# A change to a kernel

A Trainium2 kernel in Tile. Each change is traced through the code before it is run; then its result is given, and at the end why.

## The inputs

From the reference program:

~~~python
D_MODEL = 1024
BATCH = 1
SEQ = 1024
DEPTH = 1
DEC_BATCH = 8
DEC_SEQ = 8
PAST_LEN = 8192
PAGE_SIZE = 128
SSD_EXPAND = 2
SSD_WIDTH = SSD_EXPAND * D_MODEL
SSD_HEAD_DIM = 64
SSD_HEADS = SSD_WIDTH // SSD_HEAD_DIM
SSD_GROUPS = 8
SSD_HEADS_PER_GROUP = SSD_HEADS // SSD_GROUPS
SSD_STATE = 128
SSD_CONV = 4
SSD_CHUNK = 128
SSD_CONV_DIM = SSD_WIDTH + 2 * SSD_GROUPS * SSD_STATE
S5_WIDTH = D_MODEL
S5_GROUP_SIZE = 16
S5_GROUPS = S5_WIDTH // S5_GROUP_SIZE
S5_STATE = 64
DT_MIN = 0.001
DT_MAX = 0.1
NORM_EPS = 1e-6
PROJ_SIZES = (SSD_WIDTH, SSD_CONV_DIM, SSD_HEADS, S5_WIDTH, S5_WIDTH, D_MODEL, D_MODEL)
PROJ_DIM = sum(PROJ_SIZES)
kernel_name = 'hybrid_ssd_s5_gated_decode_step'
_first_inputs = setup_inputs
_narrow_inputs = setup_inputs
~~~

The reference program's inputs, by name, type and shape:

~~~text
x_prompt: float32 [1, 1024, 1024]
x_sample: float32 [8, 8, 1024]
state_conv: float32 [1, 8, 3, 4096]
state_ssm: float32 [1, 8, 32, 64, 128]
state_s5_re: float32 [1, 8, 64, 64]
state_s5_im: float32 [1, 8, 64, 64]
norm_w: float32 [1, 1024]
w_in: float32 [1, 1024, 10272]
conv_w: float32 [1, 4, 4096]
conv_b: float32 [1, 4096]
dt_bias: float32 [1, 32]
A_log: float32 [1, 32]
D_ssd: float32 [1, 32]
ssd_norm_w: float32 [1, 2048]
w_down_ssd: float32 [1, 2048, 1024]
lam_re: float32 [1, 64, 64]
lam_im: float32 [1, 64, 64]
log_dt: float32 [1, 64]
B_re: float32 [1, 64, 64, 16]
B_im: float32 [1, 64, 64, 16]
C_re: float32 [1, 64, 16, 64]
C_im: float32 [1, 64, 16, 64]
D_s5: float32 [1, 1024]
w_glu: float32 [1, 1024, 1024]
b_glu: float32 [1, 1024]
w_down_s5: float32 [1, 1024, 1024]
w_out: float32 [1, 1024, 1024]
final_norm_w: float32 [1024]
~~~

## The kernel

This version passes the check below. Parts that the changes do not touch are left out, as marked.

~~~python
import math
from contextlib import ExitStack
from itertools import chain
import numpy as np
import concourse.bacc as bacc
import concourse.bass as bass
import concourse.tile as tile
from concourse import mybir
from concourse.bass_utils import run_bass_kernel_spmd
F32 = mybir.dt.float32
F32R = mybir.dt.float32r
I32 = mybir.dt.int32
AF = mybir.ActivationFunctionType
ALU = mybir.AluOpType
MUL, ADD, SUB, MAX, MIN = ALU.mult, ALU.add, ALU.subtract, ALU.max, ALU.min
P = 128
TOK = 1088
BLOCKS = ((0, 512), (512, 288), (800, 288))
HALF, QTR = 544, 272
RAW, SQ = 4, 7
RATE_S5 = 1.57
BEFORE = (0, 0, 0, 0, 0, 0, 1, 1, 1, 1, 1, 1, 1, 1, 1, 1, 1, 1)
BESIDE = (2, 1, 1, 1, 2, 1, 1, 2, 1, 1, 3, 1, 2, 1, 1, 0, 2, 1)
AFTER = (2, 1, 2, 2, 1, 2, 2, 1, 2, 2, 1, 2, 3, 0, 0)
WARM = 8
EPS = 1e-6
NOSYNC = mybir.DependencyInfo(mybir.DependencyClass.NoSync, mybir.DependencyReason.DATA)
NEG = -1e30
STORES = {2: ((0, 2), (2, 4), (4, 6), (6, 8)), 5: ((0, 1), (5, 6), (1, 3), (6, 7), (3, 5), (7, 8))}
W_GLU, W_DS5, W_DSSD, W_OUT = 80, 88, 96, 112
C_ID, C_TRI, C_NEG, C_STRI, C_SNEG, C_SBLK, C_EYE, C_ONE, C_R4, C_S3, C_S4 = 0, 128, 256, 384, 448, 512, 576, 592, 720, 724, 728
NCONST = 760
K_NW, K_CW, K_CB, K_SNW, K_BG, K_DS, K_D5, K_DTB, K_AL, K_FW = 0, 8, 136, 168, 184, 192, 208, 216, 248, 280
NPACK = 288
class Ordered:
    def __init__(self, tc, engine):
        self.tc, self.engine, self.last, self.filler = tc, engine, None, None
        self.every, self.count = 1, 0
    def __getattr__(self, name):
        f = getattr(self.engine, name)
        def call(*args, **kw):
            ins = f(*args, **kw).ins
            if self.last is not None:
                self.tc.add_manual_dep(ins, self.last.name, NOSYNC, reason="order")
            self.last = ins
            self.count += 1
            if self.filler and self.count % self.every == 0:
                filler, self.filler = self.filler, None
                next(filler, None)
                self.filler = filler
        return call
class Kernel:
    def __init__(self, ctx, tc, a):
        self.ctx, self.tc, self.a, self.nc = ctx, tc, a, tc.nc
        self.n = 0
        self.pe = Ordered(tc, tc.nc.tensor)
        self.sync0 = Ordered(tc, tc.nc.sync)
        self.side = []
        self.credit = 0.0
        self.sums = self.s0 = None
    def pool(self, name, side=None, **kw):
        p = self.tc.tile_pool(name=name, bufs=1, side=side, reuse_waits="tile", **kw)
        return p
    def name(self, s):
        self.n += 1
        return f"{s}_{self.n}"
    def t(self, pool, shape, tag, bufs=1, dt=F32):
        return pool.tile(shape, dt, tag=tag, bufs=bufs, name=self.name(tag))
    def mm(self, *args, **kw):
        self.pe.matmul(*args, **kw)
    def tr(self, *args):
        self.pe.transpose(*args)
    def psum(self, tag):
        bufs = {"d": 3, "t": 2, "y": 2, "s": 1}[tag]
        return self.pp.tile([P, 512], F32, tag=tag, bufs=bufs, name=self.name("ps" + tag))
    def rsqrt_steps(self, pool, v, shape, tag, V):
        y = self.t(pool, shape, tag + "y")
        w = self.t(pool, shape, tag + "w")
        V.tensor_scalar(y.bitcast(I32), v.bitcast(I32), 1, None, op0=ALU.logical_shift_right)
        yield y
        V.tensor_scalar(y.bitcast(I32), y.bitcast(I32), -1, 0x5F3759DF, op0=MUL, op1=ADD)
        yield y
        V.tensor_scalar(v, v, -0.5, None, op0=MUL)
        yield y
        for _ in range(3):
            V.tensor_tensor(w, v, y, op=MUL)
            yield y
            V.tensor_tensor(w, w, y, op=MUL)
            yield y
            V.scalar_tensor_tensor(y, w, 1.5, y, op0=ADD, op1=MUL)
            yield y
    def rsqrt(self, pool, v, shape, tag, V=None):
        for y in self.rsqrt_steps(pool, v, shape, tag, V or self.nc.vector):
            pass
        return y
    def weights(self, idx, sync=None, S=None, V=None, cut=0):
        nc = self.nc
        raw = self.t(self.wp, [P, 8, P], "raw", 2)
        hi = self.t(self.wp, [P, 8, P], "whi", 2, F32R)
        lo = self.t(self.wp, [P, 8, P], "wlo", 2, F32R)
        (sync or nc.sync).dma_start(raw, self.a["wt"][idx])
        if S is None:
            for part in (slice(0, cut), slice(cut, 8)) if cut else (slice(0, 8),):
                self.split([x[:, part] for x in (hi, lo, raw)], nc.scalar, nc.vector)
        return hi, lo, raw
    @staticmethod
    def split(w, S, V):
        hi, lo, raw = w
        S.copy(hi, raw)
        V.tensor_tensor(lo, raw, hi.bitcast(F32), op=SUB)
    def dense(self, idx, xh, xl, evac, blocks=BLOCKS, w=None, mid=None):
        wh, wl, _ = w or self.weights(idx)
        n = 8
        for bi, (b0, nb) in enumerate(blocks):
            ps = self.psum("d")
            for k in range(n):
                if mid and k == 4:
                    mid()
                for j, (l, m) in enumerate(((wh, xh), (wl, xh), (wh, xl))):
                    self.mm(ps[:, :nb], l[:, k], m[k][:, b0:b0 + nb],
                            start=k == 0 and j == 0, stop=k == n - 1 and j == 2)
            evac(bi, b0, nb, ps[:, :nb])
            yield nb * len(blocks) / TOK if len(blocks) > 1 else 1
    def drive(self, main, rate=0.0):
        for part in main:
            self.credit += next(rate, 1) if hasattr(rate, "__next__") else rate * (part or 1)
            while self.credit >= 1:
                self.credit -= 1
                self.stage()
    def stage(self):
        while self.side:
            try:
                next(self.side[0])
                return True
            except StopIteration:
                self.side.pop(0)
        return False
    def flush(self):
        while self.stage():
            pass
        self.credit = 0.0
    def cmul_steps(self, E, tmp, shape, ore, oim, ar, ai, br, bi, tag="cm"):
        for o, x, y, op in ((ore, br, bi, SUB), (oim, bi, br, ADD)):
            t1 = self.t(tmp, shape, tag + "1")
            t2 = self.t(tmp, shape, tag + "2")
            E.tensor_tensor(t1, ar, x, op=MUL)
            yield
            E.tensor_tensor(t2, ai, y, op=MUL)
            yield
            E.tensor_tensor(o, t1, t2, op=op)
            yield
    def cmul(self, *args, **kw):
        for _ in self.cmul_steps(*args, **kw):
            pass
    def setup(self):
# ... lines 156 to 160 left out
        self.dp = ctx.enter_context(self.tc.tile_pool(name="dram", bufs=1, space=bass.MemoryType.DRAM))
        self.cn = self.t(self.cp, [P, NCONST], "cn")
        self.pk = self.t(self.cp, [P, NPACK], "pk")
# ... lines 164 to 167 left out
        self.ones = cn[:, C_ONE:C_ONE + P]
        self.d = {}
        for nm, sh in (("cs", [32, TOK]), ("yz", [16, P, TOK]), ("ssq", [8, TOK]), ("rs", [8, TOK]),
                       ("dt", [P, TOK]), ("sz5", [8, P, TOK]), ("ta", [8, P, TOK]), ("tb", [8, P, TOK]), ("mb", [8, P, TOK])):
            self.d[nm] = [self.dp.tile(sh[1:], F32, tag=f"{nm}{i}", name=f"d_{nm}{i}") for i in range(sh[0])] \
                if len(sh) == 3 else self.dp.tile(sh, F32, tag=nm, name=f"d_{nm}")
    def zt(self):
        return self.t(self.sg, [P, 512], "zt", 3)
    def norm_in(self, tiles, dst, V, params):
        nc, a, pk = self.nc, self.a, self.pk
        S, G = Ordered(self.tc, nc.scalar), Ordered(self.tc, nc.gpsimd)
# ... lines 179 to 181 left out
        ws, bank, raw = {}, {}, {}
        W = HALF // 4
        nw = lambda k: pk[:, K_NW + k:K_NW + k + 1]
        sl = lambda h: slice(HALF * h, HALF * h + HALF)
        part = lambda h, b: slice(HALF * h + QTR * b, HALF * h + QTR * b + QTR)
        def weight(j, cuts=(0, 8)):
            ws[j] = [self.t(self.wp, [P, 8, P], tag, 2, dt) for tag, dt in (("whi", F32R), ("wlo", F32R), ("raw", F32))]
            for k in zip(cuts, cuts[1:]):
                sync.dma_start(ws[j][2][:, slice(*k)], a["wt"][tiles[j]][:, slice(*k)])
                yield
        def weight_split(j, k0, k1):
            wh, wl, wr = (x[:, k0:k1] for x in ws[j])
            S.copy(wh, wr)
            V.tensor_tensor(wl, wr, wh.bitcast(F32), op=SUB)
        def product(j, h, k):
            wh, wl, _ = ws[j]
            for b in range(2):
                if k == 0:
                    bank[j, h, b] = self.psum("tdyddtyd"[4 * h + 2 * (j % 2) + b])
                for i, (l, m) in enumerate(((wh, self.hh), (wl, self.hh), (wh, self.hl))):
                    self.mm(bank[j, h, b][:, :QTR], l[:, k], m[k][:, part(h, b)], start=k + i == 0, stop=k == 7 and i == 2)
# ... lines 203 to 221 left out
        def some(g, n):
            for _ in range(n):
                next(g, None)
        with ExitStack() as st:
# ... lines 226 to 234 left out
            rsb = self.t(p0, [P, TOK], "rsb")
            def load(h, k):
                xr[h, k] = self.t(p0, [P, HALF], "x", 16)
                sync.dma_start(xr[h, k], a["xt"][:, k, sl(h)])
            def split_hi(k, h):
                S.activation(self.hh[k][:, sl(h)], xr[h, k], AF.Copy, scale=nw(k))
            def split_lo(k, h):
                V.scalar_tensor_tensor(self.hl[k][:, sl(h)], xr[h, k], nw(k), self.hh[k][:, sl(h)].bitcast(F32), op0=MUL, op1=SUB)
            def square(k, h):
                sq[h, k] = self.t(p0, [P, HALF], "sq", SQ)
                S.activation(sq[h, k], xr[h, k], AF.Square)
            def add(h, ks):
                acc[h] = acc[h] or self.psum("s")
                for k in ks:
                    for j in range(4):
                        self.mm(acc[h][32 * j:32 * j + 32, :W], on, sq[h, k][:, W * j:W * j + W], start=k == 0, stop=k == 7)
            def norms(h):
                v = self.t(p0, [P, W], "v")
                V.tensor_scalar(v, acc[h][:, :W], 1.0 / 1024, EPS, op0=MUL, op1=ADD)
                rs = self.rsqrt(p0, v, [P, W], "r", V)
                half[h] = self.t(p0, [P, 4, W], "sq", SQ)
                V.tensor_tensor(half[h], rs.unsqueeze(1).to_broadcast([P, 4, W]),
                                self.cn[:, C_R4:C_R4 + 4].unsqueeze(2).to_broadcast([P, 4, W]), op=MUL)
            def spread(h, b):
                ps = self.psum("s")
                self.mm(ps[:, :QTR], self.ones, half[h][:, 2 * b:2 * b + 2].rearrange("p j w -> p (j w)"), start=True, stop=True)
                S.copy(rsb[:, part(h, b)], ps[:, :QTR])
            def steps(h, b, tag):
                ps = self.psum(tag)[:, :QTR]
                for k in range(8):
                    j = k % 4
                    self.mm(ps[32 * j:32 * j + 32], wd[:, k], xr[h, k][:, QTR * b:QTR * b + QTR], start=k < 4, stop=k > 3)
                o = self.zt()[:, :QTR]
                V.tensor_tensor(o, ps, rsb[:, part(h, b)], op=MUL)
                sync.dma_start(self.d["dt"][:, part(h, b)], o)
# ... lines 270 to 282 left out
            def gate(z, th, out):
                V.scalar_tensor_tensor(z, th, 1.0, z, op0=ADD, op1=MUL)
                sync.dma_start(out, z)
            def finish(h):
                def scale(k):
                    V.tensor_tensor(xr[h, k], xr[h, k], rsb[:, sl(h)], op=MUL)
                scale(0)
                scale(1)
                for k in range(8):
                    if k < 6:
                        scale(k + 2)
                    split_hi(k, h)
                    split_lo(k, h)
                    yield
# ... lines 297 to 333 left out
            A = pair(0, 0, 4)
# ... lines 335 to 344 left out
            A = pair(0, 1, 4)
# ... lines 346 to 369 left out
            A = pair(2, 0, 4)
# ... lines 371 to 382 left out
            A = pair(2, 1, 4)
# ... lines 384 to 401 left out
        V.filler = None
# ... lines 403 to 405 left out
    def decays(self, p):
        nc, pk, cn = self.nc, self.pk, self.cn
        V, S = nc.vector, nc.scalar
        W = 288
# ... lines 410 to 416 left out
        ps = self.psum("t")
# ... lines 418 to 429 left out
        S.activation(e, e, AF.Exp, scale=-1.0)
        V.tensor_scalar(s, e, 2.0, None, op0=ADD)
        V.reciprocal(s, s)
        V.tensor_tensor(s, s, e, op=MUL)
        V.tensor_tensor(s2, s, s, op=MUL)
# ... lines 435 to 437 left out
        V.scalar_tensor_tensor(q, q, 1.0, s, op0=ADD, op1=MUL)
        V.tensor_scalar(v, v, 0.0, None, op0=MAX)
        V.scalar_tensor_tensor(dt, q, 2.0, v, op0=MUL, op1=ADD)
# ... lines 441 to 446 left out
        for _ in range(7):
            yield
        row = self.t(p, [32, 1115], "xc", 8)[:, :TOK]
        for c0 in (0, 4):
# ... lines 451 to 455 left out
        ps = self.psum("s")
# ... lines 457 to 459 left out
        ps = self.psum("t")
# ... lines 461 to 486 left out
    def conv_tile(self, p, idx, mt, out):
        nc = self.nc
        V, S, G = nc.vector, nc.scalar, nc.gpsimd
# ... lines 490 to 493 left out
        def evac(bi, b0, nb, ps):
            if bi < 2:
                S.copy(xp[:, 3 + b0:3 + b0 + nb], ps)
            else:
                S.copy(xp[:, 3 + b0:1027], ps[:, :224])
                S.copy(sv[:, :, 3:11], ps[:, 224:].rearrange("p (b t) -> p b t", t=8))
                G.tensor_copy(self.cso[:, mt, 0], xp[:, 1024:1027])
                G.tensor_copy(self.cso[:, mt, 1:9], sv[:, :, 8:11])
                xc = self.t(p, [P, 1115], "xc", 8)
                cw = lambda j: self.cwh[:, mt * 4 + j:mt * 4 + j + 1]
                W = 1112
                S.activation(xc[:, :W], xp[:, 3:], AF.Identity, bias=self.cwh[:, 128 + mt:129 + mt], scale=cw(3))
                for j in (2, 1, 0):
                    V.scalar_tensor_tensor(xc[:, :W], xp[:, j:j + W], cw(j), xc[:, :W], op0=MUL, op1=ADD)
                S.activation(xp[:, :W], xc[:, :W], AF.Tanh)
                V.scalar_tensor_tensor(xc[:, :W], xp[:, :W], 1.0, xc[:, :W], op0=ADD, op1=MUL)
                out.append(xc)
        yield from self.dense(idx, self.hh, self.hl, evac)
    def gate_tile(self, p, idx, out):
        nc = self.nc
        sz = self.t(p, [P, TOK], "sz", 3)
        out.append(sz)
        def evac(bi, b0, nb, ps):
            th = self.zt()
            nc.scalar.activation(th[:, :nb], ps, AF.Tanh, scale=0.5)
            nc.vector.scalar_tensor_tensor(sz[:, b0:b0 + nb], th[:, :nb], 1.0, ps, op0=ADD, op1=MUL)
        yield from self.dense(idx, self.hh, self.hl, evac)
    def silu_evac(self, dst, b0, ps, sync=None):
        nc, nb = self.nc, ps.shape[1]
        th = self.zt()
        nc.scalar.activation(th[:, :nb], ps, AF.Tanh, scale=0.5)
        nc.vector.scalar_tensor_tensor(th[:, :nb], th[:, :nb], 1.0, ps, op0=ADD, op1=MUL)
        (sync or nc.sync).dma_start(dst[:, b0:b0 + nb], th[:, :nb])
    def silu_out(self, idx, dst, cut=0):
        w = self.weights(idx, cut=cut)
        yield from self.dense(idx, self.hh, self.hl, lambda bi, b0, nb, ps: self.silu_evac(dst, b0, ps), w=w)
    def tanh_out(self, idx, dst):
        nc = self.nc
        def evac(bi, b0, nb, ps):
            th = self.zt()
            nc.scalar.activation(th[:, :nb], ps, AF.Tanh, scale=0.5)
            nc.sync.dma_start(dst[:, b0:b0 + nb], th[:, :nb])
        yield from self.dense(idx, self.hh, self.hl, evac)
    def ssd(self, p, g, xcs, szs):
        nc, a = self.nc, self.a
        V, S, G = nc.vector, nc.scalar, nc.gpsimd
        x0, x1, Bc, Cc = xcs
        def load(g):
            s0 = self.t(p, [P, 8, 256], "s0")
            nc.sync.dma_start(s0, a["s0"][g])
            return s0
# ... lines 545 to 549 left out
        def prepare(c):
            smp = c == 8
            L = 64 if smp else P
# ... lines 553 to 606 left out
        def earlier():
            C = chunk[8][3][3]
# ... lines 609 to 651 left out
        def round_(r):
            bx, x3 = chunk[8][-1][r]
            for tag, b in ((("s", 0), ("t", 2)), (("y", 0), ("y", 2)))[r]:
                sp = self.psum(tag)
                for j in range(2):
                    self.mm(sp[:, 256 * j:256 * j + 256], bx[:, b + j], x3, start=True, stop=True)
                sv = s0[:, 4 * r + b:4 * r + b + 2].rearrange("p b q -> p (b q)")
                V.tensor_tensor(sv, sv, sp, op=ADD)
# ... lines 660 to 688 left out
        def sums():
            ps = self.psum("s")
            for j in range(4):
                for q in range(n):
                    self.mm(ps[32 * j:32 * j + 32, :272], self.ones[:, :32], xcs[q][:, 272 * j:272 * j + 272], start=q == 0, stop=q == n - 1)
            r = self.zt()[:, :272]
            S.copy(r, ps[:, :272])
            for j in range(4):
                nc.sync.dma_start(self.d["ssq"][g:g + 1, 272 * j:272 * j + 272], r[32 * j:32 * j + 1])
        self.sums = sums
    def s5_params(self, p, px, V):
        nc, a = self.nc, self.a
        G = nc.gpsimd
# ... lines 702 to 747 left out
        step, _ = yield from exp(x, 32, "ex1", False)
# ... lines 749 to 758 left out
        c1 = 6.28125
        c2 = float(np.float32(np.floor((two_pi - c1) * 2 ** 22) / 2 ** 22))
        c3 = float(np.float32(two_pi - c1 - c2))
        def reduce(x):
            n = tm("rn", 32)
            V.tensor_scalar(n, x, 1.0 / two_pi, 12582912.0, op0=MUL, op1=ADD)
            yield
            V.tensor_scalar(n, n, 12582912.0, None, op0=SUB)
            yield
            for c in (c1, c2, c3):
                V.scalar_tensor_tensor(x, n, -c, x, op0=MUL, op1=ADD)
                yield
# ... lines 771 to 775 left out
        V.tensor_scalar(h, ang, 0.5, None, op0=MUL)
        yield
        V.tensor_tensor(h2, h, h, op=MUL)
# ... lines 779 to 784 left out
        V.scalar_tensor_tensor(sn, sn, 1.0, h, op0=ADD, op1=MUL)
# ... lines 786 to 792 left out
        V.scalar_tensor_tensor(sin, cs, 1.0, sn, op0=ADD, op1=MUL)
        yield
        V.tensor_scalar(sin, sin, 2.0, None, op0=MUL)
# ... lines 796 to 798 left out
        V.tensor_scalar(cos, cm1, 1.0, None, op0=ADD)
        yield
        a_re, a_im = tm("a_re"), tm("a_im")
        V.tensor_tensor(a_re, mag, cos, op=MUL)
        yield
        V.tensor_tensor(a_im, mag, sin, op=MUL)
# ... lines 805 to 811 left out
        V.tensor_tensor(den, lr, lr, op=MUL)
        yield
        V.tensor_tensor(t2, li, li, op=MUL)
        yield
        V.tensor_tensor(den, den, t2, op=ADD)
# ... lines 817 to 868 left out
    def u_tile(self, p, i):
        nc = self.nc
        S = nc.scalar
        ub = self.t(p, [P, 8, 136], "ub", 1)
        def evac(bi, b0, nb, ps):
            npr = min(nb, 1024 - b0)
            S.copy(ub[:, :, 8 + b0 // 8:8 + (b0 + npr) // 8], ps[:, :npr].rearrange("p (c j) -> p j c", j=8))
            if npr < nb:
                S.copy(ub[:, :, 0:8], ps[:, npr:].rearrange("p (c j) -> p j c", j=8))
                nc.sync.dma_start(self.ud[i].rearrange("(j k) g c -> (k g) j c", j=8), ub)
        yield from self.dense(48 + i, self.hh, self.hl, evac)
    def s5(self, p):
        nc, a = self.nc, self.a
        V, S, G = nc.vector, nc.scalar, nc.gpsimd
        B = [dict() for _ in range(9)]
        def kernels(i):
# ... lines 885 to 887 left out
            gd = self.dp.tile([P, 240], F32, tag=f"gd{i}", name=f"d_gd{i}")
# ... lines 889 to 891 left out
            CA = self.t(p, [P, 2, 4, 9, 16], "CA", 3)
# ... lines 893 to 929 left out
        def inputs(i):
            b = B[i]
            ps4 = slice(4 * i, 4 * i + 4)
            U = b["U"] = self.t(p, [P, 8, 136], "U", 2)
# ... lines 934 to 993 left out
        def run(g, n=99):
            for _, _ in zip(range(n), g):
                yield
# ... lines 997 to 1000 left out
        for i in range(9):
            if i < 8:
# ... lines 1003 to 1006 left out
                yield
                yield from run(inp, 2)
                for _ in inp:
                    pass
                yield
            if i:
                yield from outputs(i - 1)
            if i < 7:
                yield from run(ker[i + 1])
        nc.sync.dma_start(a["s5o"], self.fin)
    def gelu_tile(self, p, i):
        nc = self.nc
        V, S = nc.vector, nc.scalar
        yl = self.t(p, [P, 8, 136], "yl", 2)
        nc.sync.dma_start(yl, self.yd[i].rearrange("(i k) g c -> (k g) i c", i=8))
        yg = self.t(p, [P, TOK], "yg", 2)
        S.activation(yg[:, :1024].rearrange("p (c j) -> p j c", j=8), yl[:, :, 8:], AF.Gelu_apprx_tanh)
        S.activation(yg[:, 1024:].rearrange("p (c j) -> p j c", j=8), yl[:, :, :8], AF.Gelu_apprx_tanh)
        S.copy(self.yh[i], yg)
        V.tensor_tensor(self.yl[i], yg, self.yh[i].bitcast(F32), op=SUB)
    def glu(self, p, gh, gl):
        nc, pk = self.nc, self.pk
        V, S, G = nc.vector, nc.scalar, nc.gpsimd
        bh = self.t(p, [P, 8], "bh")
        V.tensor_scalar(bh, pk[:, K_BG:K_BG + 8], 0.5, None, op0=MUL)
        for m in range(8):
            sz = self.t(p, [P, TOK], "sz", 2)
            nc.sync.dma_start(sz, self.d["sz5"][m])
            y = self.t(p, [P, TOK], "y", 1)
            G.tensor_tensor(y, self.yh[m].bitcast(F32), self.yl[m].bitcast(F32), op=ADD)
            G.tensor_tensor(sz, sz, y, op=MUL)
            def evac(bi, b0, nb, ps):
                sl = slice(b0, b0 + nb)
                t = self.zt()[:, :nb]
                S.activation(t, ps, AF.Tanh, scale=0.5, bias=bh[:, m:m + 1])
                V.scalar_tensor_tensor(t, t, 1.0, sz[:, sl], op0=ADD, op1=MUL)
                S.activation(gh[m][:, sl], t, AF.Copy, scale=0.25)
                V.scalar_tensor_tensor(gl[m][:, sl], t, 0.25, gh[m][:, sl].bitcast(F32), op0=MUL, op1=SUB)
            yield from self.dense(W_GLU + m, self.yh, self.yl, evac)
    def down_s5(self, gh, gl):
        nc = self.nc
        for m in range(8):
            def evac(bi, b0, nb, ps):
                sl = slice(b0, b0 + nb)
                tb = self.zt()[:, :nb]
                nc.sync.dma_start(tb, self.d["tb"][m][:, sl])
                nc.vector.scalar_tensor_tensor(tb, tb, 1.0, ps, op0=ADD, op1=MUL)
                nc.sync.dma_start(self.d["mb"][m][:, sl], tb)
            yield from self.dense(W_DS5 + m, gh, gl, evac)
    def group_norms(self, p):
        nc = self.nc
        V = nc.vector
        v = self.t(p, [P, 68], "gv")
        flat = lambda d: d.rearrange("g t -> (g t)").rearrange("(p c) -> p c", c=68)
        nc.sync.dma_start(v, flat(self.d["ssq"]))
        V.tensor_scalar(v, v, 1.0 / 256, EPS, op0=MUL, op1=ADD)
        r = self.rsqrt(p, v, [P, 68], "gn")
        nc.sync.dma_start(flat(self.d["rs"]), r)
    def yn_block(self, p, t0, hs, ls):
        nc = self.nc
        V, S = nc.vector, nc.scalar
        for k in range(16):
            if k % 2 == 0:
                rb = self.t(p, [P, HALF], "rb", 2)
                nc.sync.dma_start(rb, self.d["rs"][k // 2:k // 2 + 1, t0:t0 + HALF].partition_broadcast(P).rearrange("p o t -> p (o t)"))
            yz = self.t(p, [P, HALF], "yz", 3)
            nc.sync.dma_start(yz, self.d["yz"][k][:, t0:t0 + HALF])
            V.scalar_tensor_tensor(yz, yz, self.pk[:, K_SNW + k:K_SNW + k + 1], rb, op0=MUL, op1=MUL)
            h, l = self.t(p, [P, HALF], "ynh", 16, F32R), self.t(p, [P, HALF], "ynl", 16, F32R)
            S.copy(h, yz)
            V.tensor_tensor(l, yz, h.bitcast(F32), op=SUB)
            hs.append(h)
            ls.append(l)
            yield
    def down_ssd(self, p, t0, yn, mh, ml):
        nc = self.nc
        V, S = nc.vector, nc.scalar
        for m in range(8):
            ta, mb = self.t(p, [P, HALF], "ta", 2), self.t(p, [P, HALF], "mb", 2)
            nc.sync.dma_start(ta, self.d["ta"][m][:, t0:t0 + HALF])
            nc.sync.dma_start(mb, self.d["mb"][m][:, t0:t0 + HALF])
            ps = [self.psum("d") for _ in range(2)]
            for half in range(2):
                wh, wl, _ = self.weights(W_DSSD + 2 * m + half)
                for q in range(2):
                    qs = slice(QTR * q, QTR * q + QTR)
                    for k in range(8):
                        yh, yl = (c[8 * half + k][:, qs] for c in yn)
                        for j, (l, r) in enumerate(((wh, yh), (wl, yh), (wh, yl))):
                            self.mm(ps[q][:, :QTR], l[:, k], r, start=half + k + j == 0, stop=half == 1 and k == 7 and j == 2)
                    if half == 1:
                        V.scalar_tensor_tensor(ta[:, qs], ta[:, qs], 1.0, ps[q][:, :QTR], op0=ADD, op1=MUL)
                        V.tensor_tensor(ta[:, qs], ta[:, qs], mb[:, qs], op=ADD)
                        S.activation(mh[m][:, qs], ta[:, qs], AF.Copy, scale=0.5)
                        V.scalar_tensor_tensor(ml[m][:, qs], ta[:, qs], 0.5, mh[m][:, qs].bitcast(F32), op0=MUL, op1=SUB)
                    yield
    def out_proj(self, p, t0, mh, ml, last):
        nc, a = self.nc, self.a
        V, S, G = nc.vector, nc.scalar, nc.gpsimd
        xo = [self.t(p, [P, 8, QTR], "xo", 2) for _ in range(2)]
        for q in range(2):
            nc.sync.dma_start(xo[q], a["xt"][:, :, t0 + QTR * q:t0 + QTR * q + QTR])
        acc, rp = [None, None], {}
        total = [self.t(p, [P, QTR], "fs", 2) for _ in range(2)]
        W = QTR // 4
        todo = []
        sync = Ordered(self.tc, nc.sync)
        if last:
            V, S = Ordered(self.tc, V), Ordered(self.tc, S)
        def add(q, sqs):
            acc[q] = self.psum("y")
            for sq in sqs:
                for j in range(4):
                    self.mm(acc[q][32 * j:32 * j + 32, :W], self.ones[:, :32], sq[:, W * j:W * j + W],
                            start=sq is sqs[0], stop=sq is sqs[-1])
        def norm(q):
            v = self.t(p, [P, W], "fv", 2)
            V.tensor_scalar(v, acc[q][:, :W], 1.0 / 1024, EPS, op0=MUL, op1=ADD)
            for rs in self.rsqrt_steps(p, v, [P, W], "fr", V):
                yield
            ex[q] = self.t(p, [P, 4, W], "fx", 2)
            V.tensor_tensor(ex[q], rs.unsqueeze(1).to_broadcast([P, 4, W]),
                            self.cn[:, C_R4:C_R4 + 4].unsqueeze(2).to_broadcast([P, 4, W]), op=MUL)
        def spread(q):
            rp[q] = self.psum("t")
            self.mm(rp[q][:, :QTR], self.ones, ex[q].rearrange("p j w -> p (j w)"), start=True, stop=True)
        def result(q, n):
            rc = self.zt()
            if n > 2:
                S.copy(rc[:, :QTR], rp[q][:, :QTR])
            for i in range(n):
                o = xo[q][:, i]
                V.scalar_tensor_tensor(o, o, self.pk[:, K_FW + i:K_FW + i + 1], rp[q][:, :QTR], op0=MUL, op1=MUL)
            if n == 2:
                S.copy(rc[:, :QTR], rp[q][:, :QTR])
            for i in range(n, 8):
                o = xo[q][:, i]
                G.tensor_scalar(o, o, self.pk[:, K_FW + i:K_FW + i + 1], 1.0, op0=MUL, op1=MUL)
                G.tensor_tensor(o, o, rc[:, :QTR], op=MUL)
            for i in STORES[n]:
                sync.dma_start(a["y"][:, slice(*i), t0 + QTR * q:t0 + QTR * q + QTR], xo[q][:, slice(*i)])
        ws, ex, first = {}, {}, []
        order = [(m, q) for m in range(8) for q in range(2)]
        if last:
            order[12:] = [(6, 0), (7, 0), (6, 1), (7, 1)]
        for m, q in order:
            if m not in ws:
                ws[m] = self.weights(W_OUT + m)
            def evac(_, b0, nb, ps):
                o = xo[q][:, m]
                V.tensor_tensor(o, o, ps, op=ADD)
                for _ in chain(*first):
                    pass
                sq = total[q] if m == 0 else self.zt()
                S.activation(sq[:, :nb], o, AF.Square)
                if 0 < m < 7:
                    G.tensor_tensor(total[q], total[q], sq[:, :nb], op=ADD)
                if todo:
                    add(*todo.pop())
                if m == 7:
                    todo.append((q, (total[q], sq)))
            def mid():
                add(*todo.pop())
                first.append(norm(0))
                for _ in zip(range(5), first[0]):
                    pass
            yield from self.dense(None, mh, ml, evac, blocks=((QTR * q, QTR),), w=ws[m], mid=mid if last and (m, q) == (6, 1) else None)
        def end():
            if last:
                spread(0)
                result(0, 2)
            add(*todo.pop())
            for q in (1,) if last else (0, 1):
                for _ in norm(q):
                    pass
                yield
                spread(q)
                result(q, 5)
        self.ending = end()
    def build(self):
        nc, a = self.nc, self.a
        self.setup()
        right, left = ExitStack(), ExitStack()
        self.hp = right.enter_context(self.pool("hT", side="right"))
        self.ud = [self.dp.tile([P, 8, 136], F32, tag=f"ud{i}", name=f"d_ud{i}") for i in range(8)]
        self.yd = [self.dp.tile([P, 8, 136], F32, tag=f"yd{i}", name=f"d_yd{i}") for i in range(8)]
        p = left.enter_context(self.pool("s5", side="left"))
        V = Ordered(self.tc, nc.vector)
        with ExitStack() as sx:
            params = self.s5_params(p, sx.enter_context(self.pool("s5x", side="left")), V)
            start = self.norm_in([56 + m for m in range(6)], self.d["sz5"], V, params)
            next(start)
# ... lines 1199 to 1203 left out
        py = left.enter_context(self.pool("s5y", side="left"))
# ... lines 1205 to 1223 left out
        self.side = [dec]
# ... lines 1225 to 1241 left out
        self.yh = [self.t(p, [P, TOK], f"yh{k}", dt=F32R) for k in range(8)]
        self.yl = [self.t(p, [P, TOK], f"yl{k}", dt=F32R) for k in range(8)]
        with ExitStack() as st:
# ... lines 1245 to 1247 left out
            for m in range(5, 8):
                self.drive(self.tanh_out(72 + m, self.d["tb"][m]))
        right.close()
        pg = right.enter_context(self.pool("y5g", side="right"))
        gh = [self.t(pg, [P, TOK], f"gh{k}", dt=F32R) for k in range(8)]
        gl = [self.t(pg, [P, TOK], f"gl{k}", dt=F32R) for k in range(8)]
        with ExitStack() as st:
            self.drive(self.glu(st.enter_context(self.pool("glu", side="left")), gh, gl))
        left.close()
        p = left.enter_context(self.pool("yn", side="left"))
        self.group_norms(p)
        yn = [], []
        self.side = [self.yn_block(p, 0, *yn)]
        self.drive(self.down_s5(gh, gl), 0.75)
        self.flush()
        right.close()
        pr = right.enter_context(self.pool("out", side="right"))
        for b in range(2):
            mh = [self.t(pr, [P, HALF], f"mh{k}", dt=F32R) for k in range(8)]
            ml = [self.t(pr, [P, HALF], f"ml{k}", dt=F32R) for k in range(8)]
            self.drive(self.down_ssd(pr, HALF * b, yn, mh, ml), 0.34)
            self.flush()
            if b == 0:
                yn = [], []
                self.side = [self.yn_block(p, HALF, *yn)]
            self.drive(self.out_proj(pr, HALF * b, mh, ml, b == 1), 1.1 * (b == 0))
            self.flush()
            self.side = [self.ending]
        self.flush()
        right.close()
# ... lines 1278 to 1297 left out
_PERM = (np.arange(8)[:, None, None] * 128 + np.arange(8)[None, None, :] * 16 + np.arange(16)[None, :, None]).reshape(-1)
def _tiles(w):
    K, M = w.shape
    return w.reshape(K // P, P, M // P, P).transpose(2, 1, 0, 3)
def _pairs(v):
    r = v.reshape((32, 2) + v.shape[1:])
    return np.ascontiguousarray(r.transpose((1, 2, 0) + tuple(range(3, r.ndim))).reshape((P, 32) + v.shape[2:]))
# ... lines 1305 to 1311 left out
        for c0 in (2048 + 256 * g, 2048 + 256 * g + 128, 4096 + 128 * g, 5120 + 128 * g, 256 * g, 256 * g + 128):
# ... lines 1313 to 1321 left out
    pk = np.zeros((P, NPACK), np.float32)
# ... lines 1323 to 1341 left out
    xt = x.T.reshape(8, P, TOK).transpose(1, 0, 2)
    return {"wt": wt, "wdt": wdt, "xt": xt, "cn": _consts(), "pk": pk, "cst": cst, "s0": s0,
            "s5p": s5p, "s5b": s5b, "s5c": s5c, "s5s": s5s}
_OUTS = {"y": (P, 8, TOK), "conv": (P, 32, 9, 3), "ssm_p": (8, P, 256), "ssm_s": (8, P, 8, 256), "s5o": (P, 2, 32, 9)}
def host_out(r):
    y = np.asarray(r["y"]).transpose(2, 1, 0).reshape(TOK, 1024)
    cv = np.asarray(r["conv"]).transpose(2, 3, 1, 0).reshape(9, 3, 4096)
    sp = np.asarray(r["ssm_p"]).transpose(0, 2, 1).reshape(1, 1, 32, 64, P)
    ss = np.asarray(r["ssm_s"]).transpose(2, 0, 3, 1).reshape(1, 8, 32, 64, P)
    s5 = np.asarray(r["s5o"]).reshape(2, 64, 2, 32, 9).transpose(2, 4, 3, 0, 1).reshape(2, 9, 64, 64)
    c = np.ascontiguousarray
    return (c(y[:1024].reshape(1, 1024, 1024)), c(y[1024:].reshape(8, 8, 1024)), c(cv[:1][None]), c(sp),
            c(s5[0, 8:][None]), c(s5[1, 8:][None]), c(cv[1:][None]), c(ss), c(s5[0, :8][None]), c(s5[1, :8][None]))
def build(tc, nc, a, **kw):
    with ExitStack() as ctx:
        Kernel(ctx, tc, a).build(**kw)
def kernel(**inputs):
    arrays = {k: np.ascontiguousarray(v) for k, v in host_in(**inputs).items()}
    nc = bacc.Bacc("TRN2", target_bir_lowering=False, num_devices=1)
    a = {k: nc.dram_tensor(k, v.shape, mybir.dt.from_np(v.dtype), kind="ExternalInput").ap() for k, v in arrays.items()}
    for k, s in _OUTS.items():
        a[k] = nc.dram_tensor(k, s, F32, kind="ExternalOutput").ap()
    with tile.TileContext(nc) as tc:
        build(tc, nc, a)
    r = run_bass_kernel_spmd(nc, [arrays], core_ids=[0])
    return host_out(r.results[0])
~~~

## The check

Each version is built for the chip and then run in the instruction-level simulator with its race detector on. The run must end, and the outputs must be finite and agree with the reference within bounds. A version can fail by a data race, a semaphore race, a deadlock, NaN or inf, wrong values, a read of memory that it has not written, or a refusal by the build. The simulator fills memory that was never written with NaN and refuses most reads of bytes that still belong to an earlier tile. Tile gives a tile its slot at its first write; tiles of one tag take their slots in the order in which the code first writes them, while other ready work may be reordered; a deadlock over slots is found when the kernel is built.

## Change 1, to the kernel above

~~~diff
--- before.py
+++ after.py
@@ -18,6 +18,7 @@
 BLOCKS = ((0, 512), (512, 288), (800, 288))
 HALF, QTR = 544, 272
 RAW, SQ = 4, 7
+PARTS = (((0, 512),), ((512, 288), (800, 288)))
 RATE_S5 = 1.57
 BEFORE = (0, 0, 0, 0, 0, 0, 1, 1, 1, 1, 1, 1, 1, 1, 1, 1, 1, 1)
 BESIDE = (2, 1, 1, 1, 2, 1, 1, 2, 1, 1, 3, 1, 2, 1, 1, 0, 2, 1)
@@ -26,7 +27,6 @@
 EPS = 1e-6
 NOSYNC = mybir.DependencyInfo(mybir.DependencyClass.NoSync, mybir.DependencyReason.DATA)
 NEG = -1e30
-STORES = {2: ((0, 2), (2, 4), (4, 6), (6, 8)), 5: ((0, 1), (5, 6), (1, 3), (6, 7), (3, 5), (7, 8))}
 W_GLU, W_DS5, W_DSSD, W_OUT = 80, 88, 96, 112
 C_ID, C_TRI, C_NEG, C_STRI, C_SNEG, C_SBLK, C_EYE, C_ONE, C_R4, C_S3, C_S4 = 0, 128, 256, 384, 448, 512, 576, 592, 720, 724, 728
 NCONST = 760
@@ -73,24 +73,20 @@
     def psum(self, tag):
         bufs = {"d": 3, "t": 2, "y": 2, "s": 1}[tag]
         return self.pp.tile([P, 512], F32, tag=tag, bufs=bufs, name=self.name("ps" + tag))
-    def rsqrt_steps(self, pool, v, shape, tag, V):
-        y = self.t(pool, shape, tag + "y")
-        w = self.t(pool, shape, tag + "w")
-        V.tensor_scalar(y.bitcast(I32), v.bitcast(I32), 1, None, op0=ALU.logical_shift_right)
-        yield y
-        V.tensor_scalar(y.bitcast(I32), y.bitcast(I32), -1, 0x5F3759DF, op0=MUL, op1=ADD)
-        yield y
+    def rsqrt_steps(self, v, y, w, V):
+        V.tensor_scalar(y, v, -0.5, None, op0=ALU.pow)
+        yield
         V.tensor_scalar(v, v, -0.5, None, op0=MUL)
-        yield y
-        for _ in range(3):
-            V.tensor_tensor(w, v, y, op=MUL)
-            yield y
-            V.tensor_tensor(w, w, y, op=MUL)
-            yield y
-            V.scalar_tensor_tensor(y, w, 1.5, y, op0=ADD, op1=MUL)
-            yield y
+        yield
+        V.tensor_tensor(w, v, y, op=MUL)
+        yield
+        V.tensor_tensor(w, w, y, op=MUL)
+        yield
+        V.scalar_tensor_tensor(y, w, 1.5, y, op0=ADD, op1=MUL)
+        yield
     def rsqrt(self, pool, v, shape, tag, V=None):
-        for y in self.rsqrt_steps(pool, v, shape, tag, V or self.nc.vector):
+        y, w = self.t(pool, shape, tag + "y"), self.t(pool, shape, tag + "w")
+        for _ in self.rsqrt_steps(v, y, w, V or self.nc.vector):
             pass
         return y
     def weights(self, idx, sync=None, S=None, V=None, cut=0):
@@ -114,8 +110,8 @@
         for bi, (b0, nb) in enumerate(blocks):
             ps = self.psum("d")
             for k in range(n):
-                if mid and k == 4:
-                    mid()
+                if mid and k == mid[0]:
+                    mid[1]()
                 for j, (l, m) in enumerate(((wh, xh), (wl, xh), (wh, xl))):
                     self.mm(ps[:, :nb], l[:, k], m[k][:, b0:b0 + nb],
                             start=k == 0 and j == 0, stop=k == n - 1 and j == 2)
@@ -1020,9 +1016,11 @@
         yl = self.t(p, [P, 8, 136], "yl", 2)
         nc.sync.dma_start(yl, self.yd[i].rearrange("(i k) g c -> (k g) i c", i=8))
         yg = self.t(p, [P, TOK], "yg", 2)
-        S.activation(yg[:, :1024].rearrange("p (c j) -> p j c", j=8), yl[:, :, 8:], AF.Gelu_apprx_tanh)
+        yv = yg[:, :1024].rearrange("p (c j) -> p j c", j=8)
+        for j in (0, 4):
+            S.activation(yv[:, j:j + 4], yl[:, j:j + 4, 8:], AF.Gelu_apprx_tanh)
         S.activation(yg[:, 1024:].rearrange("p (c j) -> p j c", j=8), yl[:, :, :8], AF.Gelu_apprx_tanh)
-        S.copy(self.yh[i], yg)
+        V.tensor_copy(self.yh[i], yg)
         V.tensor_tensor(self.yl[i], yg, self.yh[i].bitcast(F32), op=SUB)
     def glu(self, p, gh, gl):
         nc, pk = self.nc, self.pk
@@ -1043,15 +1041,20 @@
                 S.activation(gh[m][:, sl], t, AF.Copy, scale=0.25)
                 V.scalar_tensor_tensor(gl[m][:, sl], t, 0.25, gh[m][:, sl].bitcast(F32), op0=MUL, op1=SUB)
             yield from self.dense(W_GLU + m, self.yh, self.yl, evac)
-    def down_s5(self, gh, gl):
+    def down_s5(self, p, gh, gl):
         nc = self.nc
+        tbs = []
+        def load(m):
+            tbs.append(self.t(p, [P, TOK], "tb", 2))
+            nc.sync.dma_start(tbs[m], self.d["tb"][m])
+        load(0)
         for m in range(8):
+            if m < 7:
+                load(m + 1)
             def evac(bi, b0, nb, ps):
-                sl = slice(b0, b0 + nb)
-                tb = self.zt()[:, :nb]
-                nc.sync.dma_start(tb, self.d["tb"][m][:, sl])
+                tb = tbs[m][:, b0:b0 + nb]
                 nc.vector.scalar_tensor_tensor(tb, tb, 1.0, ps, op0=ADD, op1=MUL)
-                nc.sync.dma_start(self.d["mb"][m][:, sl], tb)
+                nc.sync.dma_start(self.d["mb"][m][:, b0:b0 + nb], tb)
             yield from self.dense(W_DS5 + m, gh, gl, evac)
     def group_norms(self, p):
         nc = self.nc
@@ -1062,53 +1065,61 @@
         V.tensor_scalar(v, v, 1.0 / 256, EPS, op0=MUL, op1=ADD)
         r = self.rsqrt(p, v, [P, 68], "gn")
         nc.sync.dma_start(flat(self.d["rs"]), r)
-    def yn_block(self, p, t0, hs, ls):
+    def yn_block(self, p, blocks, hs, ls):
         nc = self.nc
         V, S = nc.vector, nc.scalar
+        t0, n = blocks[0][0], sum(nb for _, nb in blocks)
         for k in range(16):
             if k % 2 == 0:
-                rb = self.t(p, [P, HALF], "rb", 2)
-                nc.sync.dma_start(rb, self.d["rs"][k // 2:k // 2 + 1, t0:t0 + HALF].partition_broadcast(P).rearrange("p o t -> p (o t)"))
-            yz = self.t(p, [P, HALF], "yz", 3)
-            nc.sync.dma_start(yz, self.d["yz"][k][:, t0:t0 + HALF])
+                rb = self.t(p, [P, n], "rb", 2)
+                nc.sync.dma_start(rb, self.d["rs"][k // 2:k // 2 + 1, t0:t0 + n].partition_broadcast(P).rearrange("p o t -> p (o t)"))
+            yz = self.t(p, [P, n], "yz", 3)
+            nc.sync.dma_start(yz, self.d["yz"][k][:, t0:t0 + n])
             V.scalar_tensor_tensor(yz, yz, self.pk[:, K_SNW + k:K_SNW + k + 1], rb, op0=MUL, op1=MUL)
-            h, l = self.t(p, [P, HALF], "ynh", 16, F32R), self.t(p, [P, HALF], "ynl", 16, F32R)
+            h, l = self.t(p, [P, n], "ynh", 16, F32R), self.t(p, [P, n], "ynl", 16, F32R)
             S.copy(h, yz)
             V.tensor_tensor(l, yz, h.bitcast(F32), op=SUB)
             hs.append(h)
             ls.append(l)
             yield
-    def down_ssd(self, p, t0, yn, mh, ml):
+    def down_ssd(self, p, blocks, yn, mh, ml):
         nc = self.nc
         V, S = nc.vector, nc.scalar
+        t0, n = blocks[0][0], sum(nb for _, nb in blocks)
         for m in range(8):
-            ta, mb = self.t(p, [P, HALF], "ta", 2), self.t(p, [P, HALF], "mb", 2)
-            nc.sync.dma_start(ta, self.d["ta"][m][:, t0:t0 + HALF])
-            nc.sync.dma_start(mb, self.d["mb"][m][:, t0:t0 + HALF])
-            ps = [self.psum("d") for _ in range(2)]
+            ta, mb = self.t(p, [P, n], "ta", 2), self.t(p, [P, n], "mb", 2)
+            nc.sync.dma_start(ta, self.d["ta"][m][:, t0:t0 + n])
+            nc.sync.dma_start(mb, self.d["mb"][m][:, t0:t0 + n])
+            ps = [self.psum("d") for _ in blocks]
             for half in range(2):
                 wh, wl, _ = self.weights(W_DSSD + 2 * m + half)
-                for q in range(2):
-                    qs = slice(QTR * q, QTR * q + QTR)
+                for q, (b0, nb) in enumerate(blocks):
+                    qs = slice(b0 - t0, b0 - t0 + nb)
                     for k in range(8):
                         yh, yl = (c[8 * half + k][:, qs] for c in yn)
                         for j, (l, r) in enumerate(((wh, yh), (wl, yh), (wh, yl))):
-                            self.mm(ps[q][:, :QTR], l[:, k], r, start=half + k + j == 0, stop=half == 1 and k == 7 and j == 2)
+                            self.mm(ps[q][:, :nb], l[:, k], r, start=half + k + j == 0, stop=half == 1 and k == 7 and j == 2)
                     if half == 1:
-                        V.scalar_tensor_tensor(ta[:, qs], ta[:, qs], 1.0, ps[q][:, :QTR], op0=ADD, op1=MUL)
+                        V.scalar_tensor_tensor(ta[:, qs], ta[:, qs], 1.0, ps[q][:, :nb], op0=ADD, op1=MUL)
                         V.tensor_tensor(ta[:, qs], ta[:, qs], mb[:, qs], op=ADD)
                         S.activation(mh[m][:, qs], ta[:, qs], AF.Copy, scale=0.5)
                         V.scalar_tensor_tensor(ml[m][:, qs], ta[:, qs], 0.5, mh[m][:, qs].bitcast(F32), op0=MUL, op1=SUB)
                     yield
-    def out_proj(self, p, t0, mh, ml, last):
+    def out_proj(self, p, blocks, mh, ml, last):
         nc, a = self.nc, self.a
         V, S, G = nc.vector, nc.scalar, nc.gpsimd
-        xo = [self.t(p, [P, 8, QTR], "xo", 2) for _ in range(2)]
-        for q in range(2):
-            nc.sync.dma_start(xo[q], a["xt"][:, :, t0 + QTR * q:t0 + QTR * q + QTR])
+        t0, nb = blocks[0]
+        n = 4 * len(blocks)
+        xo = [self.t(p, [P, n, nb], "xo", 2) for _ in range(2)]
+        for i in range(2):
+            if n == 4:
+                nc.sync.dma_start(xo[i], a["xt"][:, 4 * i:4 * i + 4, t0:t0 + nb])
+            else:
+                nc.sync.dma_start(xo[i], a["xt"][:, :, t0 + nb * i:t0 + nb * i + nb])
+        of = lambda q, m: xo[m // 4][:, m % 4] if n == 4 else xo[q][:, m]
         acc, rp = [None, None], {}
-        total = [self.t(p, [P, QTR], "fs", 2) for _ in range(2)]
-        W = QTR // 4
+        total = [self.t(p, [P, nb], "fs", 2) for _ in blocks]
+        W = nb // 4
         todo = []
         sync = Ordered(self.tc, nc.sync)
         if last:
@@ -1120,45 +1131,52 @@
                     self.mm(acc[q][32 * j:32 * j + 32, :W], self.ones[:, :32], sq[:, W * j:W * j + W],
                             start=sq is sqs[0], stop=sq is sqs[-1])
         def norm(q):
-            v = self.t(p, [P, W], "fv", 2)
+            ps = self.psum("s")
+            v, y, w = (ps[:, P * j:P * j + W] for j in range(3))
             V.tensor_scalar(v, acc[q][:, :W], 1.0 / 1024, EPS, op0=MUL, op1=ADD)
-            for rs in self.rsqrt_steps(p, v, [P, W], "fr", V):
-                yield
+            yield from self.rsqrt_steps(v, y, w, V)
             ex[q] = self.t(p, [P, 4, W], "fx", 2)
-            V.tensor_tensor(ex[q], rs.unsqueeze(1).to_broadcast([P, 4, W]),
+            V.tensor_tensor(ex[q], y.unsqueeze(1).to_broadcast([P, 4, W]),
                             self.cn[:, C_R4:C_R4 + 4].unsqueeze(2).to_broadcast([P, 4, W]), op=MUL)
         def spread(q):
             rp[q] = self.psum("t")
-            self.mm(rp[q][:, :QTR], self.ones, ex[q].rearrange("p j w -> p (j w)"), start=True, stop=True)
-        def result(q, n):
-            rc = self.zt()
-            if n > 2:
-                S.copy(rc[:, :QTR], rp[q][:, :QTR])
-            for i in range(n):
-                o = xo[q][:, i]
-                V.scalar_tensor_tensor(o, o, self.pk[:, K_FW + i:K_FW + i + 1], rp[q][:, :QTR], op0=MUL, op1=MUL)
-            if n == 2:
-                S.copy(rc[:, :QTR], rp[q][:, :QTR])
-            for i in range(n, 8):
-                o = xo[q][:, i]
-                G.tensor_scalar(o, o, self.pk[:, K_FW + i:K_FW + i + 1], 1.0, op0=MUL, op1=MUL)
-                G.tensor_tensor(o, o, rc[:, :QTR], op=MUL)
-            for i in STORES[n]:
-                sync.dma_start(a["y"][:, slice(*i), t0 + QTR * q:t0 + QTR * q + QTR], xo[q][:, slice(*i)])
+            self.mm(rp[q][:, :nb], self.ones, ex[q].rearrange("p j w -> p (j w)"), start=True, stop=True)
+        few = (0, 1), range(2, 8), ((0, 2), (2, 4), (4, 6), (6, 8))
+        most = (3, 4, 5, 6, 7), range(3), ((3, 4), (0, 1), (4, 6), (1, 3), (6, 8))
+        shares = (few, most) if last else (most,)
+        def result(q, share):
+            mine, theirs, stores = share
+            rc = self.zt()[:, :nb]
+            if len(mine) > 2:
+                S.copy(rc, rp[q][:, :nb])
+            for i in mine:
+                o = of(q, i)
+                V.scalar_tensor_tensor(o, o, self.pk[:, K_FW + i:K_FW + i + 1], rp[q][:, :nb], op0=MUL, op1=MUL)
+            if len(mine) == 2:
+                S.copy(rc, rp[q][:, :nb])
+            for i in theirs:
+                G.tensor_tensor(of(q, i), of(q, i), rc, op=MUL)
+            for i, j in stores:
+                b = blocks[q][0]
+                for c0, c1 in ((i, j),) if n == 8 or j <= 4 or i >= 4 else ((i, 4), (4, j)):
+                    src = xo[q][:, c0:c1] if n == 8 else xo[c0 // 4][:, c0 % 4:c0 % 4 + c1 - c0]
+                    sync.dma_start(a["y"][:, c0:c1, b:b + nb], src)
         ws, ex, first = {}, {}, []
-        order = [(m, q) for m in range(8) for q in range(2)]
+        order = [(m, q) for m in range(8) for q in range(len(blocks))]
         if last:
             order[12:] = [(6, 0), (7, 0), (6, 1), (7, 1)]
         for m, q in order:
             if m not in ws:
                 ws[m] = self.weights(W_OUT + m)
             def evac(_, b0, nb, ps):
-                o = xo[q][:, m]
+                o = of(q, m)
                 V.tensor_tensor(o, o, ps, op=ADD)
                 for _ in chain(*first):
                     pass
                 sq = total[q] if m == 0 else self.zt()
                 S.activation(sq[:, :nb], o, AF.Square)
+                if m in shares[q][1]:
+                    S.activation(o, o, AF.Copy, scale=self.pk[:, K_FW + m:K_FW + m + 1])
                 if 0 < m < 7:
                     G.tensor_tensor(total[q], total[q], sq[:, :nb], op=ADD)
                 if todo:
@@ -1170,18 +1188,18 @@
                 first.append(norm(0))
                 for _ in zip(range(5), first[0]):
                     pass
-            yield from self.dense(None, mh, ml, evac, blocks=((QTR * q, QTR),), w=ws[m], mid=mid if last and (m, q) == (6, 1) else None)
+            at = {(6, 1): (4, mid), (7, 1): (7, lambda: spread(0))}.get((m, q)) if last else None
+            yield from self.dense(None, mh, ml, evac, blocks=((nb * q, nb),), w=ws[m], mid=at)
         def end():
             if last:
-                spread(0)
-                result(0, 2)
+                result(0, shares[0])
             add(*todo.pop())
-            for q in (1,) if last else (0, 1):
-                for _ in norm(q):
-                    pass
-                yield
-                spread(q)
-                result(q, 5)
+            q = len(blocks) - 1
+            for _ in norm(q):
+                pass
+            yield
+            spread(q)
+            result(q, shares[q])
         self.ending = end()
     def build(self):
         nc, a = self.nc, self.a
@@ -1257,20 +1275,21 @@
         p = left.enter_context(self.pool("yn", side="left"))
         self.group_norms(p)
         yn = [], []
-        self.side = [self.yn_block(p, 0, *yn)]
-        self.drive(self.down_s5(gh, gl), 0.75)
+        self.side = [self.yn_block(p, PARTS[0], *yn)]
+        self.drive(self.down_s5(p, gh, gl), 0.75)
         self.flush()
         right.close()
         pr = right.enter_context(self.pool("out", side="right"))
-        for b in range(2):
-            mh = [self.t(pr, [P, HALF], f"mh{k}", dt=F32R) for k in range(8)]
-            ml = [self.t(pr, [P, HALF], f"ml{k}", dt=F32R) for k in range(8)]
-            self.drive(self.down_ssd(pr, HALF * b, yn, mh, ml), 0.34)
+        for b, blocks in enumerate(PARTS):
+            n = sum(nb for _, nb in blocks)
+            mh = [self.t(pr, [P, n], f"mh{k}", dt=F32R) for k in range(8)]
+            ml = [self.t(pr, [P, n], f"ml{k}", dt=F32R) for k in range(8)]
+            self.drive(self.down_ssd(pr, blocks, yn, mh, ml), 0.34)
             self.flush()
             if b == 0:
                 yn = [], []
-                self.side = [self.yn_block(p, HALF, *yn)]
-            self.drive(self.out_proj(pr, HALF * b, mh, ml, b == 1), 1.1 * (b == 0))
+                self.side = [self.yn_block(p, PARTS[1], *yn)]
+            self.drive(self.out_proj(pr, blocks, mh, ml, b == 1), 2.2 * (b == 0))
             self.flush()
             self.side = [self.ending]
         self.flush()
~~~

### Trace

1. The diff, hunk by hunk.
- Constants: `PARTS` is added and `STORES` is removed. Tokens are now split 512 / 288+288 instead of 544 / 544.
- `rsqrt_steps(v, y, w, V)`: uses `pow` with one Newton step, on tiles given by the caller. `rsqrt` allocates y and w in its pool.
- `dense`: `mid` becomes a pair (k, function).
- `gelu_tile`: the gelu is cut into two j ranges, and the hi copy moves to VectorE.
- `down_s5`: takes pool `p`, with tag `tb` in 2 slots of 4352 bytes.
- `yn_block`, `down_ssd`: widths come from `blocks`.
- `out_proj`: `xo` has two layouts, `norm` works in a PSUM tile of tag "s", the final weight is applied in `evac` by ScalarE, and `spread(0)` moves into the last dense.
- `build`: the calls follow, and the rate becomes 2.2.

2. Is the new split a full cover? `PARTS[0]` gives t0=0, n=512. `PARTS[1]` gives t0=512, n=576, with blocks at 512 and 800, and 800+288=1088=TOK. In `down_ssd`, `qs` is 0:512, then 0:288 and 288:576. In `out_proj`, `dense` gets `blocks=((nb * q, nb),)`, that is 0:512, then 0:288 and 288:576 of mh. All are in range. A 512-column fp32 output is exactly one bank.

3. Is `xo` indexed consistently? For b=0, `n = 4 * len(blocks)` is 4. Each tile holds four m's of 512 columns, loaded from `4 * i:4 * i + 4`, and `of(q, m)` gives `xo[m // 4][:, m % 4]`. For b=1, n is 8 and the index is `xo[q][:, m]`. Stores `most` are (3,4),(0,1),(4,6),(1,3),(6,8); each chunk with 0..7 occurs once and none crosses 4. The list `few` runs only with n=8. The slot of tag `xo` takes the larger size, 9216 bytes against 8192. Covered.

4. Does a slot deadlock arise with `xo`, `mh` or `tb`? The second `xo` waits for the stores of b=0. Those are in `self.ending`, set as `self.side` and run beside `down_ssd` of b=1, before `out_proj` of b=1 is traced. For `tb`, `load(m + 1)` reuses the slot of m-1. The last reads of that slot are the `mb` stores of m-1, issued earlier, and they depend on weights loaded earlier still. At m=0 loads 0 and 1 fill both slots, at m=3 load 4 waits for tile 2, and at m=7 there is no load. No cycle.

5. Does `evac` scale `o` before its square is read? `S.activation(sq[:, :nb], o, AF.Square)` comes first, then the in-place `AF.Copy` with a [P,1] scale. Tile tracks this write-after-read. With `most`, m 0..2 are scaled in `evac` and multiplied by `rc` on GpSimd, while 3..7 get both factors from VectorE. With `few`, m 2..7 and 0..1 divide the same way. Each m is scaled once, and GpSimd reads only SBUF.

6. Is `ex[0]` written before the early `spread(0)`? The order ends (6,0),(7,0),(6,1),(7,1). At (6,1), k=4, `mid` pops the group that (7,0) appended and takes five yields of `norm(0)`, which are pow, mul, two products and the Newton update. The `evac` of (6,1) drains `chain(*first)`, which writes `ex[0]`. At (7,1), k=7, `spread(0)` runs into a "t" bank, apart from the open "d" bank. Closed. In `end()`, `todo` holds the q=1 group, and for b=0 the q=0 group; both exist.

7. Do the PSUM slices fit? `(ps[:, P * j:P * j + W] for j in range(3))` with W=128 covers 0:384, and with W=72 three shorter ranges. Tag "s" has one slot, and the two norms of b=1 take it in turn. The writes are fp32, which VectorE may do.

8. Is each operand of `norm` legal? v, y and w are now all PSUM slices of one tile. `V.tensor_scalar(y, v, -0.5, None, op0=ALU.pow)` has one tensor input, and so has the scaling of v. Then come
`V.tensor_tensor(w, v, y, op=MUL)`,
`V.tensor_tensor(w, w, y, op=MUL)`,
`V.scalar_tensor_tensor(y, w, 1.5, y, op0=ADD, op1=MUL)`.
Each has two tensor inputs, and both are in PSUM. The Trainium skill's page on PSUM says that a VectorE instruction may take at most one tensor input from PSUM, that the second is otherwise read as zeros, and that the chip reports no error. The exceptions it names (pointer scalars and the match pairs) do not apply here.

9. What would follow on the chip? With the second input zero, w = v·0 = 0, then w = 0, and the update gives y = (0+1.5)·0 = 0. `ex[q]` is zero, `spread` gives zeros, and every `y` store is zero. That happens for q=0 of b=0 and for both blocks of b=1, on any schedule. Does an earlier line route an operand through SBUF? None does: `norm` creates only `ps` and `ex`. Before the change fv, fry and frw came from pool `p` in SBUF. The remaining callers of `rsqrt` still allocate y and w in an SBUF pool, so `norms` and `group_norms` are unaffected.

10. Remaining places. `pow(-0.5)` acts on mean square plus EPS, which is positive, so no NaN comes from it, and one Newton step refines it. In `norm`, `ex` has y in PSUM and `cn` in SBUF, which is one PSUM input. `result` has `o` in SBUF and `rp` in PSUM. The gelu halves cover j 0:4 and 4:8. `V.tensor_copy(self.yh[i], yg)` writes the whole tile before the subtraction reads it. SBUF growth cannot be totalled, because `setup` is partly left out.

11. Weighing. Steps 2 to 7 close. Steps 8 and 9 leave one certain fault: three VectorE instructions with two PSUM tensor inputs in the final norm, reached on every schedule. Such an operand pair is outside the hardware rules. A build that checks operands meets it first, before any value is formed. Without that check, zeros in `y` are the consequence on the chip. A simulator that models neither would let the version through. The forecast is a refusal by the build over these operands.

Verdict before the run: the build refuses it (chance of passing: 36 in 100).

### Result

The version was refused by the build.

~~~text
AssertionError: tensor_tensor: in0 and in1 cannot both be in PSUM; an instruction reads at most one non-scalar input from PSUM (copy one to SBUF first)
  line 129, in stage: next(self.side[0])
  line 1198, in end: for _ in norm(q):
  line 1137, in norm: yield from self.rsqrt_steps(v, y, w, V)
  line 81, in rsqrt_steps: V.tensor_tensor(w, v, y, op=MUL)
~~~

## Trying a fix

Step 8 found this fault: the message's `tensor_tensor` with `in0` and `in1` in PSUM is its `V.tensor_tensor(w, v, y, op=MUL)`, line 81, reached from `norm`, line 1137. All three products share `y`, so moving `y` alone to SBUF cures them; a `zt` slot adds no space.

~~~diff
--- before.py
+++ after.py
@@ -1133,5 +1133,6 @@
         def norm(q):
             ps = self.psum("s")
-            v, y, w = (ps[:, P * j:P * j + W] for j in range(3))
+            v, w = (ps[:, P * j:P * j + W] for j in range(2))
+            y = self.zt()[:, :W]
             V.tensor_scalar(v, acc[q][:, :W], 1.0 / 1024, EPS, op0=MUL, op1=ADD)
             yield from self.rsqrt_steps(v, y, w, V)
~~~

Each product now reads `v` or `w` from PSUM and `y` from SBUF. The new risk is the order of the three `zt` slots: the last block's tail writes `y`, two squares, `rc`, `y`, `rc`, and each reused slot's readers come earlier, so no cycle appears. SBUF does not grow. The build stopped in the first block's `end`, so the second block's early `spread(0)` and the values remain untested; a pass is likely. Chance of passing: 84 in 100.

The patched version was refused by the build.

~~~text
DOES NOT COMPILE: (TensorScalarPtr: I-426)Source Kernel "kernel:"File "kernel.py",line 42 [INTERNAL_ERROR] [NCC_IXCG864] ISA check failed
 6# 0x000055D9B11A259B in bin/walrus_driver
[cut]
~~~

### A second try, on top of the first

The operand fault is gone: every version-level assertion passed, and the back end now shows a fault that the first one hid. The message, cut at its end, names `TensorScalarPtr` I-426 and line 42, which is `ins = f(*args, **kw).ins` in `Ordered`, so the instruction came through an ordered engine. It does not name the operation. The change adds one new kind of `tensor_scalar` there: `op0=ALU.pow` in `rsqrt_steps`, first reached from `norms`, which the low number 426 suits. So `pow` on VectorE is the likely refusal. The repair needs a seed from operations that passed before: the integer shift and the constant 0x5F3759DF. That seed is coarse, so the three Newton steps return with it. GpSimd would not do, since `norm` keeps `v` in PSUM.

~~~diff
--- before.py
+++ after.py
@@ -75,14 +75,17 @@
         return self.pp.tile([P, 512], F32, tag=tag, bufs=bufs, name=self.name("ps" + tag))
     def rsqrt_steps(self, v, y, w, V):
-        V.tensor_scalar(y, v, -0.5, None, op0=ALU.pow)
+        V.tensor_scalar(y.bitcast(I32), v.bitcast(I32), 1, None, op0=ALU.logical_shift_right)
+        yield
+        V.tensor_scalar(y.bitcast(I32), y.bitcast(I32), -1, 0x5F3759DF, op0=MUL, op1=ADD)
         yield
         V.tensor_scalar(v, v, -0.5, None, op0=MUL)
         yield
-        V.tensor_tensor(w, v, y, op=MUL)
-        yield
-        V.tensor_tensor(w, w, y, op=MUL)
-        yield
-        V.scalar_tensor_tensor(y, w, 1.5, y, op0=ADD, op1=MUL)
-        yield
+        for _ in range(3):
+            V.tensor_tensor(w, v, y, op=MUL)
+            yield
+            V.tensor_tensor(w, w, y, op=MUL)
+            yield
+            V.scalar_tensor_tensor(y, w, 1.5, y, op0=ADD, op1=MUL)
+            yield
     def rsqrt(self, pool, v, shape, tag, V=None):
         y, w = self.t(pool, shape, tag + "y"), self.t(pool, shape, tag + "w")
~~~

The seed and three steps are the operations of the version that passed, and no `pow` remains in the printed lines. New is the shift reading `v` from PSUM as int32, a 4-byte read at an aligned start; `y` stays in SBUF. `mid` takes five of now twelve yields, and `evac` drains the rest before `spread(0)`. Values past the build are still untested, and the message did not name the operation, which keeps some doubt. Chance of passing: 85 in 100.

The patched version passed the check.

The run confirms that the back end accepts the kernel once `pow` is gone, and that the values hold in the simulator; the patched version was not run on a chip. The two patches together cure both faults. They give up the `pow` seed, the single Newton step and the place of `y` in PSUM; `v` and `w` stay there. Whether fewer than three Newton steps would do was not tested.

## Why change 1 failed

Two rules decide the case. The first is on the Trainium skill's PSUM page: a VectorE instruction takes at most one tensor input from PSUM. Before the change these lines were protected because `norm` took `v` from pool `p`, and `rsqrt_steps` took `y` and `w` from the same SBUF pool.

The second rests on the runs: the back end's instruction check does not accept this VectorE `tensor_scalar` with `op0=ALU.pow`. That refusal names no operation, but replacing `pow` by the shift seed with its Newton steps, and nothing else, turned it into a pass. Before the change the seed was made by a shift, a multiply and an add on the int32 view, which the back end accepts.

The builder's operand assertion fires while the code is traced, before the back end runs, so the first fault hid the second.

On a chip. The build refuses this version, so no program exists and nothing reaches a chip.

The trace in hindsight. Step 8 decided the first refusal, and step 11 rightly put the operand check ahead of any value.

The second fault was missed. Step 10 asked of `pow` only whether its argument is positive, not whether VectorE may execute it, so "one certain fault" in step 11 was one short. Two more sentences of step 11 fall with it: without the operand check the back end would still refuse the version over `pow`, so neither zeros in `y` on a chip nor a pass in a simulator would follow.

Recounted: 4·512·4 = 8192 and 8·288·4 = 9216 bytes in step 3, five yields in step 6, and W = 128 and 72 in step 7 agree with the code.

Step 10's open SBUF total rested on the partly left-out `setup`; the patched version builds, and its `y` uses the existing `zt` slots, so space is settled for it. The accuracy of `pow` with one Newton step was never run.

To carry over. When a change moves tiles from SBUF to PSUM, count the PSUM tensor inputs of each VectorE instruction that reads them, those in shared helpers included; an instruction may take at most one, and a pointer scalar does not count. When it also brings a new operation, ask whether the engine accepts that operation, not only whether its argument is in range.
